# A change to a kernel

A Trainium2 kernel in raw Bass. Each change is traced through the code before it is run; then its result is given, and at the end why.

## The inputs

From the reference program:

~~~python
D_MODEL = 1024
BATCH = 1
SEQ = 2048
DEPTH = 2
N_META = 16
BLOCK = 128
ROPE_THETA = 10000.0
NORM_EPS = 1e-6
NEG_INF = -1e30
A_HEADS = 16
A_KV_HEADS = 2
A_HEAD_DIM = D_MODEL // A_HEADS
A_GROUP = A_HEADS // A_KV_HEADS
A_WINDOW = 128
A_Q_W = A_HEADS * A_HEAD_DIM
A_KV_W = A_KV_HEADS * A_HEAD_DIM
A_QKV = A_Q_W + 2 * A_KV_W
B_HEADS = 16
B_NOPE = 64
B_ROPE = 32
B_V = 64
B_Q_RANK = D_MODEL // 4
B_KV_RANK = D_MODEL // 8
B_IN = B_Q_RANK + B_KV_RANK + B_ROPE
N_GROUPS = 4
EXPERTS_PER_GROUP = 8
N_EXPERTS = N_GROUPS * EXPERTS_PER_GROUP
TOP_K = 2
D_EXPERT = D_MODEL // 4
MOE_BLOCK = 128
N_A_LAYERS = (DEPTH + 1) // 2
N_B_LAYERS = DEPTH // 2
kernel_name = "hybrid_swa_sink_mla_hier_moe_meta"
_drawn_inputs = setup_inputs
def setup_inputs(seed: int = 0) -> dict:
    key = jax.random.key(seed)
    ks = iter(jax.random.split(key, 32))
    f32 = jnp.float32
    def nrm(shape):
        return jax.random.normal(next(ks), shape, f32)
    def dense(shape, fan_in):
        return nrm(shape) * (fan_in ** -0.5)
    def gain(shape):
        return 1.0 + 0.02 * nrm(shape)
    return {
        "x": nrm((BATCH, SEQ, D_MODEL)),
        "meta_tokens": nrm((N_META, D_MODEL)),
        "attn_norm": gain((DEPTH, D_MODEL)),
        "ffn_norm": gain((DEPTH, D_MODEL)),
        "final_norm": gain((D_MODEL,)),
        "a_w_qkv": dense((N_A_LAYERS, D_MODEL, A_QKV), D_MODEL),
        "a_b_qkv": 0.02 * nrm((N_A_LAYERS, A_QKV)),
        "a_sinks": 0.5 * nrm((N_A_LAYERS, A_HEADS)),
        "a_w_o": dense((N_A_LAYERS, A_Q_W, D_MODEL), A_Q_W),
        "a_b_o": 0.02 * nrm((N_A_LAYERS, D_MODEL)),
        "b_w_in": dense((N_B_LAYERS, D_MODEL, B_IN), D_MODEL),
        "b_q_norm": gain((N_B_LAYERS, B_Q_RANK)),
        "b_kv_norm": gain((N_B_LAYERS, B_KV_RANK)),
        "b_w_uq": dense((N_B_LAYERS, B_Q_RANK, B_HEADS * (B_NOPE + B_ROPE)), B_Q_RANK),
        "b_w_ukv": dense((N_B_LAYERS, B_KV_RANK, B_HEADS * (B_NOPE + B_V)), B_KV_RANK),
        "b_w_o": dense((N_B_LAYERS, B_HEADS * B_V, D_MODEL), B_HEADS * B_V),
        "moe_w_group": dense((DEPTH, D_MODEL, N_GROUPS), D_MODEL),
        "moe_b_group": 0.01 * nrm((DEPTH, N_GROUPS)),
        "moe_w_router": dense((DEPTH, D_MODEL, N_EXPERTS), D_MODEL),
        "moe_b_router": 0.01 * nrm((DEPTH, N_EXPERTS)),
        "moe_w_gate": dense((DEPTH, N_EXPERTS, D_MODEL, D_EXPERT), D_MODEL),
        "moe_w_up": dense((DEPTH, N_EXPERTS, D_MODEL, D_EXPERT), D_MODEL),
        "moe_w_down": dense((DEPTH, N_EXPERTS, D_EXPERT, D_MODEL), D_EXPERT),
    }
def setup_inputs(seed=0):
    import zlib
    import numpy as np
    out = dict(_drawn_inputs(seed))
    spreads = {}
    factors = {'final_norm': 2.877,
     'a_sinks': 6.854,
     'b_q_norm': 5.696,
     'b_kv_norm': 6.176,
     'moe_b_group': 3.599}
    for name, (base, spread) in spreads.items():
        noise = np.random.default_rng([zlib.crc32(name.encode()), seed]).standard_normal(out[name].shape)
        drawn = base * np.exp(spread * noise) if base else spread * noise
        out[name] = __import__('jax').numpy.asarray(drawn.astype(out[name].dtype))
    for name, factor in factors.items():
        out[name] = (out[name] * factor).astype(out[name].dtype)
    return out
~~~

## The kernel

This version passes the check below. Parts that the changes do not touch are left out, as marked.

~~~python
import math
from contextlib import ExitStack
import concourse.bass as bass
import numpy as np
from concourse import mybir
F32 = mybir.dt.float32
F32R = mybir.dt.float32r
BF16 = mybir.dt.bfloat16
I32 = mybir.dt.int32
U32 = mybir.dt.uint32
ALU = mybir.AluOpType
ACT = mybir.ActivationFunctionType
AX = mybir.AxisListType
P = 128
# ... lines 15 to 18 left out
NT = 1 + SEQ // P
ROWS = NT * P
EPS = 1e-6
MASKED = -1e30
# ... lines 23 to 25 left out
BAND = META + 2 * P
A_SCALE = HD ** -0.5
# ... lines 28 to 37 left out
STRIDE = CAP + OVER * P
# ... lines 39 to 69 left out
def over_steps(eng, first, last, loop_from, loop_to, body, unroll=2):
# ... lines 71 to 85 left out
    def sb(self, name, shape, dt=F32):
        return self.ctx.enter_context(self.nc.sbuf_tensor(f"{self.tag}_{name}", shape, dt))
    def ps(self, name, shape, dt=F32):
        return self.ctx.enter_context(self.nc.psum_tensor(f"{self.tag}_{name}", shape, dt))
    def sem(self, name):
        self.taken.append(self.nc.alloc_semaphore(f"{self.tag}_{name}"))
        return self.taken[-1]
# ... lines 93 to 102 left out
def attention_a(nc, io, dram):
    with ExitStack() as ctx:
# ... lines 105 to 117 left out
        mask = s.sb("mask", [P, 3, BAND])
# ... lines 119 to 147 left out
        S = s.ps("S", [P, 2, 2, 512])
        PT = s.ps("PT", [P, 2, 512])
        O = s.ps("O", [P, 512])
        consts, early = s.sem("consts"), s.sem("early")
# ... lines 152 to 188 left out
        with nc.Block() as block:
            @block.sync
            def _(sp):
# ... lines 192 to 215 left out
                sp.dma_start(bqkv[:, :], bcast(io["a_b_qkv"][0, :], QKV)).then_inc(consts, 16)
                sp.dma_start(sinks[:, :], bcast(io["a_sinks"][0, :], HEADS)).then_inc(consts, 16)
                sp.dma_start(mask[:, :, :], io["mask_a"].rearrange("(t p) k -> p t k", p=P)).then_inc(consts, 16)
# ... lines 219 to 236 left out
            def _(pool):
# ... lines 238 to 243 left out
                pool.wait_ge(consts, 16 * NCONST)
                def norm(n):
# ... lines 246 to 249 left out
                    nc.gpsimd.tensor_scalar(rstd[:, n % 2:n % 2 + 1], ssq[:, n % 2:n % 2 + 1], 1.0 / D, EPS, ALU.mult, ALU.add)
# ... lines 251 to 264 left out
                def scale(H):
# ... lines 266 to 275 left out
                for n in range(NT):
# ... lines 277 to 279 left out
                    for H in (2 * n - 5, 2 * n - 4):
                        if H >= 0:
                            scale(H)
# ... lines 283 to 287 left out
                    nc.gpsimd.tensor_tensor(qr[:, 0:QW].rearrange("p (h g d) -> p g h d", g=2, d=HD),
                                            qk[:, n % 2, 0:QW].rearrange("p (g h d) -> p g h d", g=2, d=HD),
                                            rot[:, 0:QW].rearrange("p (g h d) -> p g h d", g=2, d=HD), ALU.add).then_inc(roped, 1)
# ... lines 291 to 294 left out
                    nc.gpsimd.tensor_tensor(qr[:, QW:], qk[:, n % 2, QW:], rot[:, QW:], ALU.add)
                    pool.drain().then_inc(roped, 1)
                for H in range(2 * NT - 5, NH):
                    scale(H)
            @block.scalar
            def _(act):
# ... lines 301 to 305 left out
                def square(n):
# ... lines 307 to 311 left out
                    nc.scalar.activation(xsq[:, :], x[:, n % 2, :], ACT.Square, accum_out=ssq[:, n % 2:n % 2 + 1])
# ... lines 313 to 339 left out
                for c in range(DC):
                    act.wait_ge(w_in[c % NS], 16 * (c // NS + 1))
                    nc.scalar.activation(w_hi[:, c, :], staged[c % NS], ACT.Copy, scale=gcol[:, c:c + 1]).then_inc(w_high, 1)
# ... lines 343 to 347 left out
                for q in range(NP + 6):
                    n, k = divmod(q, PAIRS)
                    job(n, k)
                    if q < NP:
# ... lines 352 to 359 left out
                        for g in range(2):
                            last = nc.scalar.activation(prob[:, H % 3, i, g, :], z[:, q % 2, g, :], ACT.Exp, bias=negmax[:, H % 2, 2 * i + g:2 * i + g + 1],
                                                        scale=-1.0, accum_out=psum_row[:, H % 2, 2 * i + g:2 * i + g + 1])
# ... lines 363 to 377 left out
            def _(dve):
# ... lines 379 to 382 left out
                def add(n, g):
# ... lines 384 to 388 left out
                    last = nc.vector.scalar_tensor_tensor(out=qk[:, n % 2, to], in0=PRJ[:, 0:to.stop - to.start], scalar=r,
                                                          in1=bqkv[:, to], op0=ALU.mult, op1=ALU.add)
                    if g == 2:
                        last = nc.vector.scalar_tensor_tensor(out=v[:, n, :], in0=PRJ[:, KVW:2 * KVW], scalar=r,
                                                              in1=bqkv[:, QW + KVW:QKV], op0=ALU.mult, op1=ALU.add)
# ... lines 394 to 406 left out
                def job(p, k):
# ... lines 408 to 415 left out
                    if k in (2, 4, 7):
                        add(p + 2, {2: 0, 4: 1, 7: 2}[k])
                def denominators(H):
# ... lines 419 to 422 left out
                    nc.vector.tensor_tensor(den[:, H % 2, :], psum_row[:, H % 2, :], sexp[:, H % 2, :], ALU.add).then_inc(totalled, 1)
# ... lines 424 to 438 left out
                dve.wait_ge(consts, 16 * NCONST)
# ... lines 440 to 447 left out
                for q in range(NP + 8):
# ... lines 449 to 451 left out
                    if q < NP:
# ... lines 453 to 456 left out
                        for g in range(2):
                            j = 2 * i + g
                            last = nc.vector.tensor_tensor_reduce(out=z[:, q % 2, g, :], in0=S[:, q % 2, g, 0:BAND], in1=mask[:, min(n, 2), :],
                                                                  scale=-A_SCALE, scalar=negsinks[:, 2 * k + g:2 * k + g + 1], op0=ALU.add, op1=ALU.min,
                                                                  accum_out=negmax[:, H % 2, j:j + 1])
                        last.then_inc(masked, 1)
                        if i == 3:
                            dve.drain()
                            nc.vector.tensor_tensor(sarg[:, H % 2, :], psinks[:, 8 * (H % 2):8 * (H % 2) + 8], negmax[:, H % 2, :], ALU.add).then_inc(sink_in, 1)
# ... lines 466 to 592 left out
def project_and_route(nc, io, dram, keep, layer):
    with ExitStack() as ctx:
# ... lines 595 to 645 left out
        junk = s.sb("junk", [P, EXPERTS])
# ... lines 647 to 654 left out
        consts = s.sem("consts")
# ... lines 656 to 687 left out
        with nc.Block() as block:
            @block.sync
            def _(sp):
# ... lines 691 to 699 left out
                def lists():
                    sp.wait_ge(zeroed, 1)
                    sp.dma_start(wr[:, :, :].rearrange("p c n -> p (c n)"), io["router"][layer, :, :]).then_inc(consts, 16)
                    sp.dma_start(br[:, 0:GROUPS], bcast(io["moe_b_group"][layer, :], GROUPS)).then_inc(keep["bias_in"], 16)
                    sp.dma_start(br[:, GROUPS:NL], bcast(io["moe_b_router"][layer, :], EXPERTS)).then_inc(keep["bias_in"], 16)
                    sp.dma_start(iota[:, :], io["iota"]).then_inc(consts, 16)
                    sp.dma_start(info[:, :, :].rearrange("p t a -> p (t a)"), io["info"]).then_inc(consts, 16)
                    sp.dma_start(base[:, :], io["base"]).then_inc(consts, 16)
                    sp.dma_start(tri[:, :], io["ones_tri"]).then_inc(consts, 16)
# ... lines 709 to 754 left out
            def _(pool):
# ... lines 756 to 760 left out
                nc.gpsimd.memset(lg[:, :], -3e38)
# ... lines 762 to 764 left out
                def bias(i):
                    pool.wait_ge(res_in[i.slot], (i.uses + 1) * 16)
                    nc.gpsimd.tensor_tensor(res[:, i.slot, :], res[:, i.slot, :], bo[:, :], ALU.add).then_inc(biased, 1)
                def step(i):
                    if i.turn is None and i.c == 0 and first:
                        bias(i)
                    if i.live(T):
                        pool.wait_ge(squared, i.count(1, 1))
                        pool.sem_inc(held, 1)
                        nc.gpsimd.tensor_scalar(rstd[:, i.slot:i.slot + 1], ssq[:, i.slot:i.slot + 1], 1.0 / D, EPS, ALU.mult, ALU.add)
# ... lines 775 to 779 left out
                    if j.turn is None and j.c == -1:
                        pool.wait_ge(consts, 16 * 5)
# ... lines 782 to 784 left out
                    if j.live(T):
                        pool.wait_ge(placed, j.count(1, 1))
                        pool.sem_inc(held, 1)
                        for k in range(2):
                            pool.indirect_dma_start(dram["slot"], bass.IndirectOffsetOnAxis(ap=desti[:, j.slot, k:k + 1], axis=0),
# ... lines 790 to 794 left out
            def _(act):
# ... lines 796 to 811 left out
                def step(i):
# ... lines 813 to 815 left out
                    if k.live(T):
                        act.wait_ge(logits, k.count(1, 1))
                        nc.scalar.activation(gexp[:, :], lg[:, 0:GROUPS], ACT.Exp, bias=gneg[:, :], accum_out=gsum[:, :])
                        act.drain().then_inc(gexped, 1)
                        act.wait_ge(emaxed, k.count(1, 1))
                        nc.scalar.activation(eexp[:, :], emax[:, 0:2], ACT.Exp, bias=eneg[:, :], accum_out=esum[:, :])
# ... lines 822 to 828 left out
                    if i.live(T):
                        act.wait_ge(h_ready, i.count(2, 2))
                        nc.scalar.activation(hsq[:, :], h[:, i.slot, :], ACT.Square, accum_out=ssq[:, i.slot:i.slot + 1])
# ... lines 832 to 834 left out
            def _(dve):
# ... lines 836 to 847 left out
                def route(j):
                    if j.turn is None and j.c == 0:
                        dve.wait_ge(consts, 16 * 5)
# ... lines 851 to 853 left out
                    nc.vector.tensor_tensor(lg[:, 0:GROUPS], LG[:, 0:GROUPS], br[:, 0:GROUPS], ALU.add)
                    nc.vector.tensor_tensor(lg[:, 8:8 + EXPERTS], LG[:, GROUPS:NL], br[:, GROUPS:NL], ALU.add)
# ... lines 856 to 880 left out
                    nc.vector.tensor_scalar(eid[:, :], eid[:, :], gid[:, 1:2], None, ALU.add)
# ... lines 882 to 887 left out
                    nc.vector.tensor_tensor(both[:, j.slot, :], hot[:, j.slot, 0, :], hot[:, j.slot, 1, :], ALU.add).then_inc(chosen, 1)
# ... lines 889 to 896 left out
                def place_tile(j):
# ... lines 898 to 901 left out
                    nc.vector.tensor_tensor(place[:, :], RK[:, 0:EXPERTS], run[:, :], ALU.add)
                    nc.vector.tensor_copy(rowi[:, j.slot, :, :].rearrange("p k a -> p (k a)"), about[:, 3:7])
                    dve.drain()
                    for k in range(2):
                        nc.vector.tensor_tensor_reduce(out=junk[:, :], in0=hot[:, j.slot, k, :], in1=place[:, :], scale=1.0, scalar=0.0,
                                                       op0=ALU.mult, op1=ALU.add, accum_out=dest[:, k:k + 1])
                        dve.drain()
                    nc.vector.tensor_tensor(run[:, :], run[:, :], RK[:, EXPERTS:2 * EXPERTS], ALU.add)
                    nc.vector.tensor_tensor(desti[:, j.slot, :], dest[:, :], about[:, 1:3], ALU.add)
                    dve.drain()
                    dve.drain().then_inc(placed, 1)
                def step(i):
# ... lines 914 to 924 left out
                    if i.live(T):
                        for b in range(2):
# ... lines 927 to 934 left out
                            nc.vector.tensor_tensor(h[:, i.slot, 512 * b:512 * b + 512], PR[:, b, :], res[:, i.slot, 512 * b:512 * b + 512],
                                                    ALU.add).then_inc(h_ready, 1)
# ... lines 937 to 941 left out
                nc.vector.tensor_scalar(junk[:, :], cnt[:, 0:EXPERTS], -float(CAP), 0.0, ALU.add, ALU.max)
                dve.drain()
                nc.vector.reduce_sum(cnt[:, EXPERTS:EXPERTS + 1], junk[:, :], AX.X)
# ... lines 945 to 948 left out
            def _(pe):
# ... lines 950 to 969 left out
                def logit(j):
                    if j.turn is None and j.c == 0:
                        pe.wait_ge(consts, 16 * 5)
# ... lines 973 to 1004 left out
def experts(nc, io, dram, keep, layer):
    with ExitStack() as ctx:
# ... lines 1007 to 1039 left out
        early, consts = s.sem("early"), s.sem("consts")
# ... lines 1041 to 1065 left out
        with nc.Block() as block:
            @block.sync
            def _(sp):
# ... lines 1069 to 1074 left out
                def step(e):
                    if e.c == 0 and e.turn is None:
                        slots_of(e)
                        sp.dma_start(quarter[:, :], io["quarter"]).then_inc(early, 16)
                        sp.dma_start(ident[:, :], io["ident"]).then_inc(consts, 16)
                        slots_of(e.back(-1))
                        sp.dma_start(index[:, :], io["iota"][0:1, :]).then_inc(consts, 16)
# ... lines 1082 to 1104 left out
            def _(pool):
                def gather(e):
# ... lines 1107 to 1110 left out
                    pool.indirect_dma_start(x[:, e.slot4, :], None, dram["xn"],
                                            bass.IndirectOffsetOnAxis(ap=grow[:, e.slot4, 0:1], axis=0)).then_inc(x_in[e.slot4], 16)
                    pool.indirect_dma_start(xr[:, e.slot4, :], None, xn_parts,
                                            bass.IndirectOffsetOnAxis(ap=grow[:, e.slot4, 1:2], axis=0)).then_inc(xr_in[e.slot4], 16)
                def step(e):
# ... lines 1116 to 1121 left out
                    if f.live(EXPERTS):
# ... lines 1123 to 1126 left out
                        pool.indirect_dma_start(dram["y"], bass.IndirectOffsetOnAxis(ap=prow[:, f.slot4, 0:1], axis=0),
                                                y[:, f.slot, :], None, bounds_check=2 * ROWS - 1, oob_is_err=False).then_inc(y_out[f.slot], 16)
                        pool.indirect_dma_start(y_parts, bass.IndirectOffsetOnAxis(ap=prow[:, f.slot4, 1:2], axis=0),
# ... lines 1130 to 1162 left out
            def _(dve):
# ... lines 1164 to 1166 left out
                def find_sources(e):
# ... lines 1168 to 1171 left out
                    nc.vector.tensor_scalar(grow[:, e.slot4, 1:2], slot[:, e.slot4, 1, 0:1], float(QN), quarter[:, :], ALU.mult, ALU.add)
                    nc.vector.tensor_copy(grow[:, e.slot4, 0:1], slot[:, e.slot4, 0, 0:1])
                    dve.drain().then_inc(sources, 1)
                def find_places(e):
                    if e.after(4):
                        dve.wait_ge(y_out[e.slot], (e.uses - 1) * 32)
                    nc.vector.tensor_scalar(prow[:, e.slot4, 1:2], slot[:, e.slot4, 1, 1:2], float(QN), quarter[:, :], ALU.mult, ALU.add)
# ... lines 1179 to 1184 left out
                def list_beyond(k):
                    counts, listed = keep["counts"][0:1, 0:EXPERTS], keep["extra"]
                    if k == 1:
                        dve.wait_ge(consts, 32)
                        nc.vector.tensor_scalar(limit[:, :], index[:, 0:OVER], float(P), float(CAP), ALU.mult, ALU.add)
# ... lines 1190 to 1209 left out
                    if k == 10:
                        nc.vector.tensor_tensor(ahead[:, :], index[:, 0:BEYOND], ahead[:, :], ALU.subtract)
                        nc.vector.tensor_copy(listed[0:1, 1:1 + BEYOND], whose[:, :])
                        nc.vector.tensor_scalar(first[:, :], whose[:, :], float(STRIDE), float(CAP), ALU.mult, ALU.add)
                        dve.drain()
                        nc.vector.scalar_tensor_tensor(out=listed[0:1, 1 + BEYOND:1 + 2 * BEYOND], in0=ahead[:, :], scalar=float(P), in1=first[:, :],
                                                       op0=ALU.mult, op1=ALU.add)
# ... lines 1217 to 1253 left out
            def _(pe):
                pe.wait_ge(consts, 32)
# ... lines 1256 to 1306 left out
def combine_and_project_b(nc, io, dram, keep):
    with ExitStack() as ctx:
# ... lines 1309 to 1377 left out
        with nc.Block() as block:
# ... lines 1379 to 1446 left out
            def _(pool):
                nc.gpsimd.memset(half[:, :], -0.5)
                pool.drain()
                def rope(x, rot, out, i, n):
# ... lines 1451 to 1459 left out
                    nc.gpsimd.tensor_tensor(out, out, rot, ALU.add)
                def step(i):
# ... lines 1462 to 1469 left out
                    if h_next.live():
# ... lines 1471 to 1473 left out
                        nc.gpsimd.tensor_scalar(r, ssq[:, h_next.slot:h_next.slot + 1], 1.0 / D, EPS, ALU.mult, ALU.add)
                        pool.drain()
                        nc.gpsimd.tensor_tensor(r, r, half[:, 0:1], ALU.pow).then_inc(rstd_ready, 1)
                    if i.live():
                        pool.wait_ge(csquared, i.count(1, 1))
                        pool.sem_inc(held, 1)
                        for a, n in ((0, QR), (1, KVR)):
                            nc.gpsimd.tensor_scalar(crstd[:, i.slot, a:a + 1], cssq[:, i.slot, a:a + 1], 1.0 / n, EPS, ALU.mult, ALU.add)
# ... lines 1482 to 1491 left out
            def _(act):
# ... lines 1493 to 1502 left out
                def step(i):
# ... lines 1504 to 1523 left out
                    if h_next.live():
                        act.wait_ge(summed, h_next.count(1, 1))
                        nc.scalar.activation(hsq[:, :], h[:, h_next.slot, :], ACT.Square, accum_out=ssq[:, h_next.slot:h_next.slot + 1])
# ... lines 1527 to 1529 left out
                    if i.live():
# ... lines 1531 to 1536 left out
                        nc.scalar.activation(hsq[:, 0:QR], c[:, i.slot, 0:QR], ACT.Square, accum_out=cssq[:, i.slot, 0:1])
                        nc.scalar.activation(hsq[:, QR:QR + KVR], c[:, i.slot, QR:QR + KVR], ACT.Square, accum_out=cssq[:, i.slot, 1:2])
# ... lines 1539 to 1552 left out
            def _(dve):
                dve.wait_ge(gain_in, 16)
                def normalise(i):
                    dve.wait_ge(h_in[i.slot], (i.uses + 1) * 16)
                    dve.wait_ge(y_in[i.slot], (i.uses + 1) * 16)
                    for k in range(2):
                        w = keep["weights"][:, :, k][:, tile_at(i)]
                        nc.vector.scalar_tensor_tensor(out=h[:, i.slot, :], in0=y[:, i.slot, k, :], scalar=w, in1=h[:, i.slot, :],
                                                       op0=ALU.mult, op1=ALU.add)
# ... lines 1562 to 1697 left out
                            last.then_inc(qp, 1)
                    if i.live():
                        pe.wait_ge(cn_ready, i.count(1, 1))
                        pe.wait_ge(kpe_ready, i.count(1, 1))
                        if i.after(1):
                            pe.wait_ge(c_low, j.count(1, 1))
                        for cc in range(3):
                            nc.tensor.transpose(B[:, 3, P * cc:P * cc + P], cn[:, i.slot, P * cc:P * cc + P], ident[:, :])
                        nc.tensor.transpose(B[0:ROPE, 3, 3 * P:4 * P], kpe[:, i.slot, :], ident[:, :]).then_inc(cflipped, 1)
                over_steps(pe, 0, 2 + NT, 4, NT - 1, step, unroll=4)
def attention_b(nc, io, dram):
    PAIRS = HEADS // 2
    CK = 4
    NG = (NT - 1) // 4
    RING = 6
    def tiles_of(g):
        return range(4 * g + 1, 4 * g + 5)
    def chunks_of(t):
        pieces = [(0, META)] + [(META + P * (b - 1), P) for b in range(1, t + 1)]
        return [(pieces[c][0], sum(n for _, n in pieces[c:c + CK])) for c in range(0, t + 1, CK)]
    units = []
    for p in range(PAIRS):
        for g in range(NG):
            units += [(p, g, b) for b in range(4 * g + 5)]
    NU = len(units)
    PU = NU // PAIRS
    opens = {(p, g): U for U, (p, g, b) in reversed(list(enumerate(units)))}
    closes = {(p, g): U for U, (p, g, b) in enumerate(units)}
    scans = []
    for p in range(PAIRS):
        for g in range(NG):
            for t in tiles_of(g):
                scans += [(p, g, t, c) for c in range(len(chunks_of(t)))]
    work = {U: [] for U in range(-1, NU + 8)}
    taken = 0
    for U in range(-1, NU):
        while taken < len(scans) and taken < (6 if U < 0 else min(U + 22, 2 * U + 9)):
            scan = scans[taken]
            work[U].append(("scan", *scan))
            taken += 1
            if taken == len(scans) or scans[taken][:2] != scan[:2]:
                p, g = scan[:2]
                at = work[U] if U < 0 else work[U + 1]
                at.append(("reduce", p, g))
                at.append(("shift", p, g))
                assert U < 0 or U + 1 < opens[p, g]
    for (p, g), U in closes.items():
        work[U + 4 + (3 - U) % 4].append(("divide", p, g))
    jobs = [(U, job) for U in range(-1, NU + 8) for job in work[U] if job[0] != "reduce"]
    index = {job: j for j, (U, job) in enumerate(jobs)}
    shifts = [job for U, job in jobs if job[0] == "shift"]
    shift_count = {job[1:]: k + 1 for k, job in enumerate(shifts)}
    with ExitStack() as ctx:
# ... lines 1751 to 1757 stand in the diff
        k_hi, k_lo = s.sb("k_hi", [QD + 1, 2, 2, KEYS], F32R), s.sb("k_lo", [QD, 2, 2, KEYS], F32R)
        v = s.sb("v", [P, 2, 2, NT - 1, HD])
        vlast = s.sb("vlast", [P, 2, 2, NG, HD])
        pT = s.sb("pT", [P, RING, 2, 512])
        acc = s.sb("acc", [P, 2, 2, 512])
        mx = s.sb("mx", [P, 2, NT, NG + 1])
        m = s.sb("m", [P, 2, NT])
        den = s.sb("den", [P, 2, 512])
        o = s.sb("o", [P, 2, 512])
        S = s.ps("S", [P, 2, 512])
# ... lines 1768 to 1773 stand in the diff
        v_in = s.sems("v_in", 2)
        high, low = s.sem("high"), s.sem("low")
        filled, emptied = s.sem("filled"), s.sem("emptied")
        m_ready = s.sem("m_ready")
        shifted = s.sem("shifted")
        scored = s.sem("scored")
        exped = s.sem("exped")
        summed = s.sem("summed")
        added = s.sem("added")
        o_ready = s.sem("o_ready")
        o_out = s.sems("o_out", 2)
        def width(U):
            p, g, b = units[U]
            return 512 - max(0, P * (b - 4 * g) - META)
        def keys(U):
            p, g, b = units[U]
            at = P * b if b < 4 * g + 4 else P * b + META - P
            return slice(at, at + P)
        def values(U, h):
            p, g, b = units[U]
            return v[:, p % 2, h, b, :] if b < 4 * g + 4 else vlast[:, p % 2, h, g, :]
        def masked(U):
            p, g, b = units[U]
            if b == 4 * g + 4:
                return slice(P, P + META)
            return slice(META, P) if b == 4 * g else slice(0, P)
        def raw_count(p):
            return 16 * (6 * (p % 2) + 4 * (p // 2))
        def split_piece(p, i):
            g, kind, h = i // 4, i // 2 % 2, i % 2
            if kind == 0:
                cols = slice(P * (4 * g + 1), P * (4 * g + 5))
                return q_hi[0:QD, p % 2, h, cols], q_lo[0:QD, p % 2, h, cols]
            cols = slice(META + 512 * g if g else 0, META + 512 * (g + 1))
            r = QD if p < 2 else HD
            return k_hi[0:r, p % 2, h, cols], k_lo[0:r, p % 2, h, cols]
        with nc.Block() as block:
            @block.sync
            def _(sp):
                def load_v(p):
                    b = p % 2
                    if p < 2:
                        sp.wait_ge(cleared, 1)
                    for h in range(2):
                        sp.dma_start(v[:, b, h, :, :], dram["v"][2 * p + h, :, 0:NT - 1, :]).then_inc(v_in[b], 16)
                        sp.dma_start(vlast[P - META:P, b, h, :, :], dram["v"][2 * p + h, 0:META, 4:NT:4, :]).then_inc(v_in[b], 16)
                def load(p):
                    b = p % 2
                    if p >= 2:
                        sp.wait_ge(scored, 2 * PU * (p - 1))
                    for h in range(2):
                        sp.dma_start(k_lo[0:HD, b, h, :].bitcast(F32), dram["kT"][2 * p + h]).then_inc(raw_in[b], 16)
                        if p < 2:
                            sp.dma_start(k_lo[HD:QD, b, h, :].bitcast(F32), dram["kpeT"]).then_inc(raw_in[b], 16)
                        sp.dma_start(q_lo[:, b, h, P:ROWS].bitcast(F32), dram["qT"][2 * p + h][:, P:ROWS]).then_inc(raw_in[b], 16)
                    if p >= 2:
                        sp.wait_ge(summed, PU * (p - 1))
                    load_v(p)
                oT = dram["oT"].rearrange("(n r) d -> r n d", r=P)
                def load_first(g):
                    qs, ks = slice(P * (4 * g + 1), P * (4 * g + 5)), slice(META + 512 * g if g else 0, META + 512 * (g + 1))
                    for h in range(2):
                        sp.dma_start(q_lo[:, 0, h, qs].bitcast(F32), dram["qT"][h][:, qs]).then_inc(first_in[g], 16)
                        sp.dma_start(k_lo[0:HD, 0, h, ks].bitcast(F32), dram["kT"][h][:, ks]).then_inc(first_in[g], 16)
# ... lines 1838 to 1844 stand in the diff
                load_v(0)
                for g in range(2, NG):
                    load_first(g)
                load(1)
                for U in range(-1, NU + 8):
                    if U >= PU and U % PU == 0 and U // PU + 1 < PAIRS:
                        load(U // PU + 1)
                    for kind, p, *at in work[U]:
                        if kind == "divide":
                            g = at[0]
                            sp.wait_ge(o_ready, NG * p + g + 1)
                            sp.dma_start(oT[:, 4 * g + 1:4 * g + 5, P * p:P * p + P],
                                         o[:, g % 2, :].rearrange("r (n t) -> r n t", t=P)).then_inc(o_out[g % 2], 16)
                for b in range(2):
                    sp.wait_ge(o_out[b], 16 * PAIRS * NG // 2)
            @block.gpsimd
            def _(pool):
                nc.gpsimd.memset(mx[:, :, :, :], -3e38)
                nc.gpsimd.memset(ones[:, :], 1.0)
                nc.gpsimd.memset(vlast[:, :, :, :, :], 0.0)
                pool.drain()
                for b in range(2):
                    for h in range(2):
                        nc.gpsimd.memset(k_hi[QD:QD + 1, b, h, :].bitcast(F32), 1.0)
                    pool.drain().then_inc(cleared, 1)
                def lower(p, i):
                    hi, lo = split_piece(p, i)
                    pool.wait_ge(high, 16 * p + i + 1)
                    nc.gpsimd.tensor_tensor(lo, lo.bitcast(F32), hi.bitcast(F32), ALU.subtract).then_inc(low, 1)
                    pool.drain()
                def add(U):
                    p, g, b = units[U]
                    G, n = (NG * p + g) % 2, width(U)
                    pool.wait_ge(exped, 2 * U + 2)
                    to = acc[:, G, :, 512 - n:512]
                    if U == opens[p, g]:
                        if NG * p + g >= 2:
                            before = (p, g - 2) if g >= 2 else (p - 1, g + 2)
                            pool.wait_ge(filled, index[("divide", *before)] + 1)
                        nc.gpsimd.tensor_copy(to, pT[:, U % RING, :, 0:n]).then_inc(added, 1)
                    else:
                        nc.gpsimd.tensor_tensor(to, to, pT[:, U % RING, :, 0:n], ALU.add).then_inc(added, 1)
                    pool.drain()
                for i in range(4):
                    lower(0, i)
                for U in range(NU):
                    p, u = divmod(U, PU)
                    add(U)
                    if p == 0 and u in (0, 1, 2, 3, 5, 6, 7, 8, 14, 15, 16, 17):
                        lower(0, 4 + (0, 1, 2, 3, 5, 6, 7, 8, 14, 15, 16, 17).index(u))
                    begin = 10 if p else 13
                    if p + 1 < PAIRS and u >= begin and (u - begin) % 2 == 0 and u < begin + 32:
                        lower(p + 1, (u - begin) // 2)
            @block.scalar
            def _(act):
                def raise_(p, i):
                    hi, lo = split_piece(p, i)
                    if p == 0:
                        act.wait_ge(first_in[i // 4], 16 * 6)
                    else:
                        act.wait_ge(raw_in[p % 2], raw_count(p))
                    nc.scalar.copy(hi, lo.bitcast(F32)).then_inc(high, 1)
                for i in range(8):
                    raise_(0, i)
                for U in range(NU):
                    p, u = divmod(U, PU)
                    n = width(U)
                    if U >= RING:
                        act.wait_ge(summed, U - RING + 1)
                        act.wait_ge(added, U - RING + 1)
                    for h in range(2):
                        act.wait_ge(scored, 2 * U + h + 1)
                        nc.scalar.activation(pT[:, U % RING, h, 0:n], S[:, h, 0:n], ACT.Exp, scale=B_SCALE).then_inc(exped, 1)
                    if p == 0 and u < 4:
                        for i in range(2):
                            raise_(0, 8 + 2 * u + i)
                    begin = 4 if p else 12
                    if p + 1 < PAIRS and begin <= u < begin + 8:
                        for i in range(2):
                            raise_(p + 1, 2 * (u - begin) + i)
# ... lines 1925 to 1933 stand in the diff
                    dve.drain()
                    for h in range(2):
                        last = nc.vector.reduce_max(m[:, h, t0:t1], mx[:, h, t0:t1, 0:g + 2], AX.X)
                    last.then_inc(m_ready, 1)
                def shift(j, p, g):
                    dve.wait_ge(filled, j + 1)
                    cols = slice(P * (4 * g + 1), P * (4 * g + 5))
                    nc.vector.tensor_scalar(q_hi[QD:QD + 1, p % 2, :, cols], W[QD:QD + 1, j % 2, :, :], -1.0, None, ALU.mult).then_inc(shifted, 1)
                    dve.drain().then_inc(emptied, 1)
                def divide(j, p, g):
                    G = NG * p + g
                    dve.wait_ge(filled, j + 1)
                    dve.wait_ge(summed, closes[p, g] + 1)
                    if G >= 2:
                        dve.wait_ge(o_out[g % 2], 16 * (G // 2))
                    nc.vector.reciprocal(den[:, g % 2, :], W[:, j % 2, 0, :]).then_inc(emptied, 1)
                    dve.drain()
                    nc.vector.tensor_tensor(o[:, g % 2, :], O[:, g % 2, :], den[:, g % 2, :], ALU.mult).then_inc(o_ready, 1)
                for U in range(-1, NU + 8):
                    for job in work[U]:
                        kind, *at = job
                        if kind == "scan":
                            scan(index[job], *at)
                        if kind == "reduce":
                            reduce(*at)
                        if kind == "shift":
                            shift(index[job], *at)
                        if kind == "divide":
# ... lines 1962 to 1968 stand in the diff
                    n, kb, tri = width(U), keys(U), masked(U)
                    at = P * (4 * g + 5) - n
                    if U == opens[1, 0]:
                        pe.wait_ge(cleared, 2)
                    if U == opens[p, g]:
                        pe.wait_ge(low, 16 * p + 4 * (g + 1))
                        pe.wait_ge(shifted, shift_count[p, g])
                    diagonal = b >= 4 * g
                    for h in range(2):
                        to, qs = S[:, h, 0:n], slice(at, at + n)
                        if U >= 1:
                            pe.wait_ge(exped, 2 * U + h - 1)
                        nc.tensor.matmul(to, k_hi[:, p % 2, h, kb], q_hi[:, p % 2, h, qs], start=True, stop=False)
                        nc.tensor.matmul(to, k_hi[0:QD, p % 2, h, kb], q_lo[:, p % 2, h, qs], start=False, stop=False)
                        last = nc.tensor.matmul(to, k_lo[:, p % 2, h, kb], q_hi[0:QD, p % 2, h, qs], start=False, stop=not diagonal)
                        if diagonal:
                            last = nc.tensor.matmul(S[:, h, 0:tri.stop - tri.start], identb[:, :], maskT[:, tri], start=False, stop=True)
                        last.then_inc(scored, 1)
                def room(j):
                    if j >= 2:
                        pe.wait_ge(emptied, j - 1)
                def scan(j, p, g, t, c):
# ... lines 1991 to 2004 stand in the diff
                    room(j)
                    for h in range(2):
                        for k in range(4):
                            one = m[:, h, 4 * g + 1 + k:4 * g + 2 + k]
                            last = nc.tensor.transpose(W[:, j % 2, h, P * k:P * k + P], one.to_broadcast([P, P]), ident[:, :])
                    last.then_inc(filled, 1)
                def divide(j, p, g):
                    G = NG * p + g
                    pe.wait_ge(added, closes[p, g] + 1)
                    room(j)
                    for h in range(2):
                        last = nc.tensor.matmul(W[HD * h:HD * h + HD, j % 2, 0, :], ones[:, :], acc[:, G % 2, h, :], start=True, stop=True)
                    last.then_inc(filled, 1)
                def attend(U):
                    p, g, b = units[U]
                    n, G = width(U), NG * p + g
                    pe.wait_ge(exped, 2 * U + 2)
                    if U == opens[p, g]:
                        pe.wait_ge(v_in[p % 2], 64 * (p // 2 + 1))
                        if G >= 2:
                            pe.wait_ge(o_ready, G - 1)
                    for h in range(2):
                        last = nc.tensor.matmul(O[HD * h:HD * h + HD, G % 2, 512 - n:512], values(U, h), pT[:, U % RING, h, 0:n],
                                                start=(U == opens[p, g]), stop=(U == closes[p, g]), skip_group_check=True)
                    last.then_inc(summed, 1)
                for U in range(-1, NU + 8):
                    if 0 <= U < NU:
                        score(U)
                    for job in work[U]:
                        kind, *at = job
                        if kind == "scan":
                            scan(index[job], *at)
                        if kind == "shift":
                            shift(index[job], *at)
                        if kind == "divide":
                            divide(index[job], *at)
                    if U % 4 == 3:
                        for V in range(U - 4, U):
                            if 0 <= V < NU:
                                attend(V)
def experts_beyond(nc, io, dram, keep, layer):
    extra = keep["extra"]
    def entry(at, most):
        return nc.values_load(extra[0:1, at], min_val=0, max_val=most)
    n = entry(slice(0, 1), BEYOND)
    with nc.If(n > 0):
        with nc.Fori(0, BEYOND // 8) as o:
            with nc.If(n > o * 8):
                with nc.Fori(0, 8) as i:
                    at = o * 8 + i
                    with nc.If(n > at):
                        e = entry(bass.ds(at + 1, 1), EXPERTS - 1)
                        start = entry(bass.ds(at + (1 + BEYOND), 1), EXPERTS * STRIDE)
                        expert_block(nc, io, dram, layer, e, start)
def expert_block(nc, io, dram, layer, e, start):
    with ExitStack() as ctx:
# ... lines 2061 to 2080 left out
        with nc.Block() as block:
# ... lines 2082 to 2091 left out
            def _(pool):
                pool.wait_ge(slot_in, 16)
                pool.indirect_dma_start(x[:, :], None, dram["xn"], bass.IndirectOffsetOnAxis(ap=slot[:, 0:1], axis=0)).then_inc(x_in, 16)
                pool.wait_ge(y_ready, 2)
                pool.indirect_dma_start(dram["y"], bass.IndirectOffsetOnAxis(ap=slot[:, 1:2], axis=0), y[:, :], None,
# ... lines 2097 to 2137 left out
def finish(nc, io, dram, keep, out):
    with ExitStack() as ctx:
# ... lines 2140 to 2148 left out
        consts = s.sem("consts")
# ... lines 2150 to 2161 left out
        with nc.Block() as block:
            @block.sync
            def _(sp):
                sp.dma_start(gain[:, :], bcast(io["final_norm"], D)).then_inc(consts, 16)
# ... lines 2166 to 2180 left out
            def _(pool):
                nc.gpsimd.memset(half[:, :], -0.5)
                pool.drain()
                for t in range(NB):
                    r = rstd[:, t:t + 1]
                    pool.wait_ge(squared, t + 1)
                    nc.gpsimd.tensor_scalar(r, ssq[:, t:t + 1], 1.0 / D, EPS, ALU.mult, ALU.add)
# ... lines 2188 to 2190 left out
            def _(act):
                for t in range(NB):
                    act.wait_ge(summed, t + 1)
                    nc.scalar.activation(hsq[:, :], residual(t), ACT.Square, accum_out=ssq[:, t:t + 1])
                    act.drain().then_inc(squared, 1)
            @block.vector
            def _(dve):
                def combine(t):
# ... lines 2199 to 2203 left out
                    for k in range(2):
                        nc.vector.scalar_tensor_tensor(out=residual(t), in0=y[:, t % DEEP, k, :], scalar=keep["weights"][:, t + 1, k:k + 1],
                                                       in1=residual(t), op0=ALU.mult, op1=ALU.add)
                        dve.drain()
                    dve.sem_inc(summed, 1)
                def scale(t):
# ... lines 2210 to 2214 left out
                dve.wait_ge(consts, 16)
                for t in range(NB + 1):
                    if t < NB:
                        combine(t)
                    if t >= 1:
                        scale(t - 1)
def program(nc, io, out):
    dram = {}
    def scratch(name, shape, dt=F32):
        dram[name] = nc.dram_tensor(f"scratch_{name}", shape, dt, kind="Internal").ap()
    scratch("oT", (ROWS, D))
    scratch("h", (ROWS, D))
    scratch("xn", (ROWS + P, D))
    scratch("slot", (SLOTS, 2), I32)
    scratch("y", (2 * ROWS, D))
    scratch("qT", (HEADS, QD, ROWS))
    scratch("kT", (HEADS, HD, KEYS))
    scratch("kpeT", (ROPE, KEYS))
    scratch("v", (HEADS, P, NT, HD))
    with ExitStack() as ctx:
        s = Space(nc, ctx, "keep")
        keep = {"weights": s.sb("weights", [P, NT, 2]), "counts": s.sb("counts", [P, EXPERTS + 1]),
                "extra": s.sb("extra", [P, 1 + 2 * BEYOND], I32), "bias_in": s.sem("bias_in"), "h_in": s.sem("h_in")}
        attention_a(nc, io, dram)
        project_and_route(nc, io, dram, keep, 0)
        experts(nc, io, dram, keep, 0)
        experts_beyond(nc, io, dram, keep, 0)
        combine_and_project_b(nc, io, dram, keep)
        attention_b(nc, io, dram)
        project_and_route(nc, io, dram, keep, 1)
        keep["h"] = s.sb("h", [P, EARLY, D])
        experts(nc, io, dram, keep, 1)
        experts_beyond(nc, io, dram, keep, 1)
        finish(nc, io, dram, keep, out.rearrange("o t d -> (o t) d"))
INPUTS = ["x", "meta_tokens", "attn_norm", "ffn_norm", "final_norm", "a_w_qkv", "a_b_qkv", "a_sinks", "a_w_o", "a_b_o",
          "b_w_in", "b_q_norm", "b_kv_norm", "b_w_uq", "b_w_ukv", "b_w_o", "moe_w_group", "moe_b_group",
          "moe_w_router", "moe_b_router", "moe_w_gate", "moe_w_up", "moe_w_down"]
def shape_constants():
    pos = np.zeros((NT, P), np.float32)
    pos[0, :META] = np.arange(META)
    pos[1:] = META + np.arange(SEQ).reshape(NT - 1, P)
    def table(dim):
        inv = (1.0 / (np.float32(10000.0) ** (np.arange(0, dim, 2, dtype=np.float32) / np.float32(dim)))).astype(np.float32)
        ang = (pos.reshape(-1, 1) * inv[None, :]).astype(np.float32)
        cos, sin = np.cos(ang).astype(np.float32), np.sin(ang).astype(np.float32)
        return np.concatenate([cos, cos, -sin, sin], axis=1)
    bf = np.dtype("bfloat16")
    q, k = np.arange(P)[:, None], np.arange(P)[None, :]
    mask = np.full((3, P, BAND), MASKED, np.float32)
    mask[1:, :, 0:META] = 0
    mask[2, :, META:META + P] = np.where(k > q, 0, MASKED)
    mask[:, :, META + P:] = np.where(k <= q, 0, MASKED)
    pad = (np.arange(ROWS) >= META) & (np.arange(ROWS) < P)
    info = np.zeros((ROWS, 7), np.float32)
    info[:, 0] = 1 - pad
    info[:, 1] = np.where(pad, EXPERTS * STRIDE + np.arange(ROWS) % P, 0)
    info[:, 2] = np.where(pad, EXPERTS * STRIDE + P + np.arange(ROWS) % P, 0)
    info[:, 3] = info[:, 5] = np.arange(ROWS)
    info[:, 4], info[:, 6] = 2 * np.arange(ROWS), 2 * np.arange(ROWS) + 1
    return {
        "ident": np.eye(P, dtype=np.float32),
        "identb": np.eye(P).astype(bf),
# ... lines 2277 to 2283 stand in the diff
        "iota": np.tile(np.arange(EXPERTS, dtype=np.float32), (P, 1)),
        "base": np.tile(np.arange(EXPERTS, dtype=np.float32) * STRIDE, (P, 1)),
        "info": info.reshape(NT, P, 7).transpose(1, 0, 2).reshape(P, 7 * NT),
    }
def kernel(**inputs):
    import concourse.bacc as bacc
    from concourse.bass_utils import run_bass_kernel_spmd as run
    nc = bacc.Bacc("TRN2", target_bir_lowering=False, num_devices=1)
    arrays = {name: np.ascontiguousarray(inputs[name]) for name in INPUTS}
    arrays["x"] = arrays["x"].reshape(SEQ, D)
    arrays["gain_a"] = np.ascontiguousarray(arrays["attn_norm"][0].reshape(DC, P).T)
    router = np.concatenate([arrays["moe_w_group"], arrays["moe_w_router"]], axis=2)
    arrays["router"] = np.ascontiguousarray(router.reshape(2, DC, P, -1).transpose(0, 2, 1, 3).reshape(2, P, -1))
    arrays.update(shape_constants())
    arrays = {f"in_{k}": a for k, a in arrays.items()}
    io = {k[3:]: nc.dram_tensor(k, a.shape, mybir.dt.from_np(a.dtype), kind="ExternalInput").ap() for k, a in arrays.items()}
    out = nc.dram_tensor("out", (1, SEQ, D), F32, kind="ExternalOutput").ap()
    program(nc, io, out)
    r = run(nc, [arrays], core_ids=[0])
    return r.results[0]["out"]
~~~

## The check

Each version is built for the chip and then run in the instruction-level simulator with its race detector on. The run must end, and the outputs must be finite and agree with the reference within bounds. A version can fail by a data race, a semaphore race, a deadlock, NaN or inf, wrong values, a read of memory that it has not written, or a refusal by the build. The simulator fills memory that was never written with NaN and refuses most reads of bytes that still belong to an earlier tile.

## Change 1, to the kernel above

~~~diff
--- before.py
+++ after.py
@@ -1751,7 +1751,8 @@
         s = Space(nc, ctx, "ab")
         ident = s.sb("ident", [P, P])
         identb = s.sb("identb", [P, P], BF16)
-        mask = s.sb("mask", [P, P], BF16)
+        mask = s.sb("mask", [P, 512])
+        junk = s.sb("junk", [P, 2, 2, 512], BF16)
         maskT = s.sb("maskT", [P, P + META], BF16)
         ones = s.sb("ones", [P, HD])
         q_hi, q_lo = s.sb("q_hi", [QD + 1, 2, 2, ROWS], F32R), s.sb("q_lo", [QD, 2, 2, ROWS], F32R)
@@ -1768,6 +1769,7 @@
         O = s.ps("O", [P, 2, 512])
         W = s.ps("W", [P, 2, 2, 512])
         consts = s.sem("consts")
+        masks_in = s.sem("masks_in")
         cleared = s.sem("cleared")
         raw_in = s.sems("raw_in", 2)
         first_in = s.sems("first_in", NG)
@@ -1838,7 +1840,7 @@
                         sp.dma_start(k_lo[HD:QD, 0, h, ks].bitcast(F32), dram["kpeT"][:, ks]).then_inc(first_in[g], 16)
                 load_first(0)
                 sp.dma_start(identb[:, :], io["identb"]).then_inc(consts, 16)
-                sp.dma_start(mask[:, :], io["mask_b"]).then_inc(consts, 16)
+                sp.dma_start(mask[:, :], io["mask_b"]).then_inc(masks_in, 16)
                 sp.dma_start(ident[:, :], io["ident"]).then_inc(consts, 16)
                 sp.dma_start(maskT[:, :], io["mask_bT"]).then_inc(consts, 16)
                 load_first(1)
@@ -1925,9 +1927,16 @@
             @block.vector
             def _(dve):
                 dve.wait_ge(cleared, 1)
+                dve.wait_ge(masks_in, 16)
                 def scan(j, p, g, t, c):
                     n = chunks_of(t)[c][1]
                     dve.wait_ge(filled, j + 1)
+                    if c == len(chunks_of(t)) - 1:
+                        for h in range(2):
+                            last = nc.vector.tensor_tensor_reduce(out=junk[:, j % 2, h, 0:n], in0=W[:, j % 2, h, 0:n], in1=mask[:, 512 - n:512], scale=1.0,
+                                                                  scalar=-3e38, op0=ALU.add, op1=ALU.max, accum_out=mx[:, h, t, c:c + 1])
+                        last.then_inc(emptied, 1)
+                        return
                     nc.vector.reduce_max(mx[:, :, t, c:c + 1].rearrange("p h a -> p (h a)"), W[:, j % 2, :, 0:n], AX.X).then_inc(emptied, 1)
                 def reduce(p, g):
                     t0, t1 = 4 * g + 1, 4 * g + 5
@@ -1962,7 +1971,7 @@
                             divide(index[job], *at)
             @block.tensor
             def _(pe):
-                pe.wait_ge(consts, 16 * 4)
+                pe.wait_ge(consts, 16 * 3)
                 pe.wait_ge(cleared, 1)
                 def score(U):
                     p, g, b = units[U]
@@ -1991,14 +2000,9 @@
                     lo, n = chunks_of(t)[c]
                     pe.wait_ge(high, 16 * p + 4 * (g + 1))
                     room(j)
-                    diagonal = c == len(chunks_of(t)) - 1
                     for h in range(2):
                         last = nc.tensor.matmul(W[:, j % 2, h, 0:n], q_hi[0:QD, p % 2, h, P * t:P * t + P], k_hi[0:QD, p % 2, h, lo:lo + n],
-                                                start=True, stop=not diagonal)
-                    if diagonal:
-                        d = min(P, n)
-                        for h in range(2):
-                            last = nc.tensor.matmul(W[:, j % 2, h, n - d:n], identb[:, :], mask[:, 0:d], start=False, stop=True)
+                                                start=True, stop=True)
                     last.then_inc(filled, 1)
                 def shift(j, p, g):
                     pe.wait_ge(m_ready, NG * p + g + 1)
@@ -2277,7 +2281,7 @@
         "cs_a": table(HD),
         "cs_b": table(ROPE),
         "mask_a": mask.reshape(3 * P, BAND),
-        "mask_b": np.where(k <= q, 0, MASKED).astype(bf),
+        "mask_b": np.concatenate([np.zeros((P, 512 - P)), np.where(k <= q, 0, MASKED)], axis=1).astype(np.float32),
         "mask_bT": np.concatenate([np.where(q <= k, 0, MASKED), np.where((q >= P - META) & (q - (P - META) <= k), 0, MASKED)[:, 0:META]], axis=1).astype(bf),
         "ones_tri": np.concatenate([(q < k).astype(np.float32), np.ones((P, P), np.float32)], axis=1).astype(bf),
         "quarter": (np.arange(P, dtype=np.float32) // (CAP - P)).astype(np.float32).reshape(P, 1),
~~~

### Trace

**Step 1. The diff, hunk by hunk.**
- Allocation: `mask` goes from [P, P] BF16 to [P, 512] F32. `junk` [P, 2, 2, 512] BF16 is new.
- Semaphore `masks_in` is new, in Space `ab`.
- Sync: the `mask_b` load increments `masks_in` instead of `consts`.
- Vector: a wait `masks_in >= 16` is added. For the last chunk of a tile, `scan` runs two `tensor_tensor_reduce` (W, mask, junk, mx), increments `emptied` once and returns.
- Tensor: the `consts` wait goes from 64 to 48. `scan` loses the two identity-times-mask matmuls, and the product now has `stop=True`.
- Host: `mask_b` becomes float32 [128, 512], zeros in columns 0-383 and the triangle in 384-511.

**Step 2. Space.** Growth is 2048 - 256 + 4096 = 5888 bytes per partition, so the phase is summed. ident 512, identb 256, mask 2048, junk 4096, maskT 288 and ones 256 make 7456. With ROWS = 17·128 = 2176, q_hi and q_lo take 2·34816 = 69632, giving 77088. With KEYS taken as 16 + 2048 = 2064, k_hi and k_lo take 66048, giving 143136. v 16384, vlast 4096, pT 24576 and acc 8192 give 196384. mx 680, m 136, den 4096 and o 4096 give 205392. `keep` holds weights 136, counts 132 and `extra`; `index[:, 0:BEYOND]` is loaded from one 32-wide iota row, so BEYOND is at most 32 and `extra` at most 260. The total is about 205920. The Trainium skill's page "SBUF — State Buffer" puts usable space at about 208 KiB, or 212992, so roughly 7 KB remain. `keep["h"]` is allocated only after `attention_b`. PSUM is unchanged.

**Step 3. Mask columns.** Does the slice `mask[:, 512 - n:512]` put the triangle on the diagonal block?
- t = 1: pieces 16 and 128, so n = 144 and the slice is 368:512, 16 zeros then the triangle. The old code masked W columns 16:144, the same ones.
- t = 3: n = 16 + 384 = 400, slice 112:512, triangle on 272:400.
- t = 4: five pieces; the last chunk is c = 1 with n = 128, slice 384:512, triangle only.
- t = 7: eight pieces, c = 1, n = 512, the whole mask.
- t = 16: seventeen pieces, c = 4, n = 128. mx has NG + 1 = 5 columns, so c = 4 fits.

Every last chunk holds at least 128 columns, and its final piece is the diagonal block. The columns match the removed matmul.

**Step 4. Arithmetic of the reduce.** In `attention_a` the same instruction uses `scale=-A_SCALE`, `op0=ALU.add`, `op1=ALU.min`, with the scalar seeding the minimum. Here scale is 1.0, so its place in the formula changes nothing. The seed -3e38 lies below both real scores and -1e30, and at least column k = 0 of each row's diagonal block is unmasked. The maximum is finite and real. Could the bf16 `junk` spoil it? The accumulator goes to F32 `mx`, and VectorE computes in fp32. Even a maximum rounded to bf16 would only move the shift, which is common to the numerator and `den` of a row. -1e30 is inside bf16's range, and nothing reads `junk`.

**Step 5. Legality.** in0 is one PSUM tensor, in1 and the output are in SBUF, all starting at partition 0. One PSUM tensor input is within the rule of the page "PSUM — Partial Sum Buffer". All shapes are [128, n], and `mx[:, h, t, c:c + 1]` is [128, 1]. bf16 is written to SBUF, not PSUM, and the accumulated result is F32, so low-precision accumulation does not arise.

**Step 6. Who fills mask, and the counts.** The DMA is F32 to F32 with matching [128, 512] shapes. VectorE waits `masks_in >= 16`, the full increment of its only DMA. On `consts` the remaining loads are identb, ident and maskT, 3·16 = 48, exactly the new wait. Tensor no longer reads `mask`: `score` reads `maskT`. The printed sync lines put `load_first(0)`, which has no wait, before the mask load; VectorE's early wait therefore depends on no engine that waits for VectorE.

**Step 7. W reuse.** Is one `emptied` for two instructions enough? Per job there was one increment and there is still one. The h = 0 instruction carries none, but it precedes h = 1 on the in-order VectorE queue, described as strict FIFO, and it has no long tail behind it: the next start follows the pipe emptying. The page "VectorE: DVE Perf Modes" warns that the drain is no visibility fence for a following VectorE read. Here h = 1 reads a different W bank and writes different junk and mx bytes, so no such read exists. Tensor returns to W[:, j % 2] only in job j + 2, after `emptied >= j + 1`, which is the h = 1 completion of job j. A middle trip: job 6 waits `emptied >= 5`, jobs 0-4 done, the last of that parity included.

**Step 8. Junk rewritten.** Two diagonal scans j and j' of equal parity write the same junk bytes with no drain. VectorE enters j' after `filled >= j' + 1`; Tensor raised that only after `emptied >= j' - 1`, which covers every job through j' - 2. Since j is at most j' - 2, the write is ordered through two semaphores.

**Step 9. mx readers.** `reduce` opens with `dve.drain()` before `reduce_max`, so the accumulator writes are complete. The gpsimd memset of mx precedes `cleared`, which VectorE waits on. Unused column g + 1 for t below 4g + 4 keeps -3e38. For the next pair, the scan rewrites an mx slot after the earlier `reduce` and its `m_ready`, shift and `filled` chain; the early return skips no wait.

**Step 10. The removed matmuls.** They carried no waits of their own; `high` and `room(j)` remain. Each W half is now a complete single matmul group with `start=True, stop=True`, and `last.then_inc(filled, 1)` follows the h = 1 product. Matmuls complete in program order, so h = 0 has landed too.

**Step 11. Weighing.** No fault was found. The riskiest new access is the repeated junk write together with the unsignalled h = 0 read of W; `pe.wait_ge(emptied, j - 1)` with the in-order queue closes both. Space is the second risk and leaves about 7 KB. The forecast is that the version passes.

Verdict before the run: it passes the check (chance of passing: 88 in 100).

### Result

The version passed the check. It also gave the right result on a Trainium2 chip.

## Why change 1 passed

A near version failed with a data race:

~~~text
RaceCondition: Single-core race (core 0)
WRITE(ab_junk) without proper synchronization with prior op WRITE(ab_junk) which is DVE instruction #2153, but this WRITE is only synchronized with DVE instructions through #2152.
Prior Instruction I-18813 : DVE TENSOR_TENSOR_REDUCE_ADD_MAX wait:S[ab_filled]>=1 out=[dt.float32@ab_junk_set:[[512, 128], [1, 144]], dt.float32@ab_mx_set+5:[[170, 128], [1, 1]]] in=[dt.float32@ab_W_set:[[2048, 128], [1, 144]], dt.float32@ab_mask_set+368:[[512, 128], [1, 144]], -300000000000000000000000000000000000000, 1] isa_opcode=174 verify=True op_name=TENSOR_TENSOR_REDUCE_ADD_MAX rd1_en=True subdim=0 shape=CustomDveShape.TTSS imm2=0.0 row=3 perf_max=0 stateful=False 
[cut]
~~~

From that version to this one:

~~~diff
--- before.py
+++ after.py
@@ -1753,5 +1753,5 @@
         identb = s.sb("identb", [P, P], BF16)
         mask = s.sb("mask", [P, 512])
-        junk = s.sb("junk", [P, 512])
+        junk = s.sb("junk", [P, 2, 2, 512], BF16)
         maskT = s.sb("maskT", [P, P + META], BF16)
         ones = s.sb("ones", [P, HD])
@@ -1934,5 +1934,5 @@
                     if c == len(chunks_of(t)) - 1:
                         for h in range(2):
-                            last = nc.vector.tensor_tensor_reduce(out=junk[:, 0:n], in0=W[:, j % 2, h, 0:n], in1=mask[:, 512 - n:512], scale=1.0,
+                            last = nc.vector.tensor_tensor_reduce(out=junk[:, j % 2, h, 0:n], in0=W[:, j % 2, h, 0:n], in1=mask[:, 512 - n:512], scale=1.0,
                                                                   scalar=-3e38, op0=ALU.add, op1=ALU.max, accum_out=mx[:, h, t, c:c + 1])
                         last.then_inc(emptied, 1)
~~~

The easiest place to break is the scratch output of the new reduce. VectorE issues two `tensor_tensor_reduce` instructions per diagonal scan with no drain or wait between them. In this version they write `junk[:, j % 2, h, 0:n]`, so h = 0 and h = 1 use different bytes.

The near version wrote `junk[:, 0:n]` for both. Its message names I-18813, waiting `filled >= 1`, with 144 columns, mask offset 368 and mx offset 5: job 0, t = 1, c = 0, h = 0. The second write is cut from the message; likely it is the h = 1 instruction directly behind. It was synchronized with VectorE only through #2152, one short of #2153. The rule comes from the message: queue order alone does not order two VectorE writes of the same bytes for the checker.

The `j % 2` index covers repeats. Jobs 0 and 2 share bytes, but `dve.wait_ge(filled, j + 1)` in job 2 follows Tensor's `pe.wait_ge(emptied, j - 1)`, which requires job 0's increment. That increment sits on its h = 1 instruction, behind h = 0 in the FIFO queue. Job 1 uses the other half. The same chain protects W, and `reduce` drains before it reads `mx`.

The trace in hindsight. The forecast was right. Steps 7 and 8 decided it: step 7 says h = 1 "writes different junk and mx bytes", and step 8 orders equal-parity rewrites through `emptied` and `filled`. The near version's race is exactly the case that step 7 excludes. One ground in step 7 is too strong: it says that "the next start follows the pipe emptying", but the Trainium skill's page "VectorE: DVE Perf Modes" adds that a next instruction which is not held starts earlier, and h = 1 starts in the same quadrants as h = 0. The conclusion of step 7 stands without it, and the other steps hold. The recounts hold: 205920 bytes against about 208 KiB, 48 on `consts`, and slices starting at 368, 112, 384 and 0. Step 2 rested on left-out lines for KEYS and BEYOND; the pass settles that the kernel fits. It also settles the doubts over the operands.

To carry over. When an added VectorE instruction has a scratch output nobody reads, check that output for write-after-write too: back-to-back instructions need different bytes, and each reuse needs a semaphore chain or drain that covers the earlier write.
